# A change to a kernel

A Trainium2 kernel in raw Bass. Each change is traced through the code before it is run; then its result is given, and at the end why.

## The inputs

From the reference program:

~~~python
D_MODEL = 1024
BATCH = 1
SEQ = 512
DEPTH = 2
DEC_BATCH = 8
DEC_SEQ = 1
PAST_LEN = 1024
PAGE_SIZE = 128
HEAD_DIM = 64
A_HEADS = 4
A_KV_HEADS = 2
IDX_HEADS = 4
IDX_DIM = 64
TOPK_MAX = 256
B_HEADS = 4
C_HEADS = 4
D_HEADS = 4
D_GROUPS = 2
D_STATE = 128
D_CONV = 4
D_FF = 2816
FFN_CONV = 3
N_BRANCH = 4
ROPE_THETA = 10000.0
Q_BLOCK = 128
CHUNK = 128
EPS = 1e-6
NEG = -1e30
A_Q = A_HEADS * HEAD_DIM
A_KV = A_KV_HEADS * HEAD_DIM
A_IQ = IDX_HEADS * IDX_DIM
B_W = B_HEADS * HEAD_DIM
C_W = C_HEADS * HEAD_DIM
D_W = D_HEADS * HEAD_DIM
D_BC = D_GROUPS * D_STATE
D_CONV_CH = D_W + 2 * D_BC
IN_SPLITS = (A_Q, A_KV, A_KV, A_IQ, IDX_DIM, IDX_HEADS, B_W, B_W, B_W, C_W, C_W, C_W, C_HEADS, C_HEADS, C_W, D_W, D_CONV_CH, D_HEADS, N_BRANCH * D_MODEL)
IN_W = sum(IN_SPLITS)
kernel_name = 'hybrid_dsa_stickbreak_mlstm_ssd_convffn_step'
f32 = jnp.float32
~~~

The reference program's inputs, by name, type and shape:

~~~text
x_prompt: float32 [1, 512, 1024]
x_sample: float32 [8, 1, 1024]
cache_a_k: float32 [2, 80, 128, 2, 64]
cache_a_v: float32 [2, 80, 128, 2, 64]
cache_a_kidx: float32 [2, 80, 128, 64]
cache_b_k: float32 [2, 80, 128, 4, 64]
cache_b_v: float32 [2, 80, 128, 4, 64]
state_c_C: float32 [2, 8, 4, 64, 64]
state_c_n: float32 [2, 8, 4, 64]
state_c_m: float32 [2, 8, 4]
state_d_conv: float32 [2, 8, 3, 768]
state_d_ssm: float32 [2, 8, 4, 64, 128]
state_ffn_conv: float32 [2, 8, 2, 5632]
page_table: int32 [8, 8]
norm_mix_pre: float32 [2, 1024]
norm_mix_post: float32 [2, 1024]
w_in: float32 [2, 1024, 7760]
c_b_i: float32 [2, 4]
c_b_f: float32 [2, 4]
c_norm: float32 [2, 256]
d_conv_w: float32 [2, 4, 768]
d_conv_b: float32 [2, 768]
d_dt_bias: float32 [2, 4]
d_A_log: float32 [2, 4]
d_D: float32 [2, 4]
d_norm: float32 [2, 256]
w_br_a: float32 [2, 256, 1024]
w_br_b: float32 [2, 256, 1024]
w_br_c: float32 [2, 256, 1024]
w_br_d: float32 [2, 256, 1024]
w_out: float32 [2, 1024, 1024]
norm_ffn_pre: float32 [2, 1024]
norm_ffn_post: float32 [2, 1024]
ffn_up: float32 [2, 1024, 5632]
ffn_conv_w: float32 [2, 3, 5632]
ffn_conv_b: float32 [2, 5632]
ffn_down: float32 [2, 2816, 1024]
~~~

## The kernel

This version passes the check below. Parts that the changes do not touch are left out, as marked.

~~~python
import concourse.bass as bass
from concourse import mybir
from contextlib import ExitStack
L = 2
NPR = 512
NSM = 8
TOK = NPR + NSM
HALF = TOK // 2
DM = 1024
KD = DM // 128
DFF = 2816
JF = DFF // 128
NT = NPR // 128
PAGES = 8
PAST = 1024
POOL = 80
# ... lines 17 to 19 left out
RING = 4
SLOT = 8 * 128
# ... lines 22 to 26 left out
NPROJ = 29
IKD = 29
NF = 31
MERGED = 23
T_SM, T_AV, T_BV, T_CK, T_CV, T_XX, T_XB = -1, 0, 1, 3, 5, 7, 9
# ... lines 32 to 35 left out
NV = 268
# ... lines 37 to 48 left out
C_SIN = C_COS + TOK
NC_ = C_SIN + TOK
OFF = [0, 512, 896, 1152]
TRI_W = 1280
# ... lines 53 to 58 stand in the diff
        self.sem, self.per, self.n = sem, per, 0
    def nth(self, l, k):
        return self.sem, l * self.per + k + 1
    def all(self, l):
        return self.sem, (l + 1) * self.per
def trunk_kernel(nc, x_in, pages, consts, vecs, states, c_state, d_state, k_c, v_c,
# ... lines 65 to 73 left out
    with ctx:
        def sb(name, shape, dt=f32):
            return ctx.enter_context(nc.sbuf_tensor(name, shape, dt))
        signals = []
        def sig(name, per):
            s = Signal(ctx.enter_context(nc.semaphore(name)), per)
            signals.append((name, s))
            return s
# ... lines 82 to 87 stand in the diff
        WH = sb("WH", [128, 2, SLOT], f32r)
        WL = sb("WL", [128, 2, SLOT], f32r)
        T = sb("T", [128, 11 * NT * 128 - 4 * SLOT])
        R = sb("R", [128, RING, SLOT])
        S = sb("S", [128, 5, TOK])
        with nc.sbuf_tensor("B1", [128, TRI_W], f32) as B1, nc.sbuf_tensor("B2", [128, TRI_W], f32) as B2, \
                nc.sbuf_tensor("B3", [128, TRI_W], f32) as B3:
            pass
        XL = sb("XL", [128, KD, TOK], f32r)
        K = sb("K", [128, NC_])
        V = sb("V", [128, L, NV])
# ... lines 99 to 101 left out
        PT = sb("PT", [1, NSM * PAGES], mybir.dt.int32)
        DO = sb("DO", [128, 6, 11])
        FO = sb("FO", [128, 2 * JF, 10])
# ... lines 105 to 125 left out
        PS = ctx.enter_context(nc.psum_tensor("PS", [128, 8, 512], f32))
        def kc(col, n=128, p0=0, p1=128):
            return K[p0:p1, col:col + n]
        def pair(b):
            return PS[:, b:b + 2, 0:HALF]
        def halves(ap):
            return ap.rearrange("p (a t) -> p a t", a=2)
        def bblock(i, first=0):
            bank, col = ((4, 0), (5, 0), (6, 0), (6, 256))[i]
            return PS[:, bank, col + first:col + NPR - 128 * i]
        PTR = (B3[:, 512:1024], S[:, 4, 0:512])
        ident = kc(C_ID)
        eps = K[:, C_EPS:C_EPS + 1]
        one = K[:, C_ONE:C_ONE + 1]
        loaded = sig("inputs_loaded", 0)
        pt_loaded = sig("page_table_loaded", 0)
        st_loaded = sig("states_loaded", 3 * 16)
        slot_full = [sig(f"slot{i}_full", 0) for i in range(RING)]
        tile_used = sig("tile_used", NPROJ + 2 * NU + 40 + 8 + 44 + 22)
        xt_ready = sig("normalised_ready", 16)
# ... lines 146 to 153 stand in the diff
        sum_ready = sig("sum_of_squares_ready", 2)
        root_ready = sig("root_ready", 4)
        norm_out = sig("norm_applied", 32)
        proj_out = sig("projection_copied", NPROJ)
# ... lines 158 to 256 left out
        br_used = sig("branch_merged", 32)
        up_evac = sig("up_copied", 2 * JF)
        fcv = sig("ffn_conv_done", 2 * JF)
        gl_done = sig("gelu_done", JF)
        h_ready = sig("hidden_ready", JF)
        dn_done = sig("down_chunk_done", 8)
# ... lines 263 to 267 left out
        tiles_per = tile_used.per
        FIRST = {"K": CUT, "V": NPROJ + NU, "gate": NPROJ + 2 * NU, "out": NPROJ + 2 * NU + 40,
                 "up": NPROJ + 2 * NU + 48, "down": NPROJ + 2 * NU + 92}
        full_at, at = [], [0] * RING
        for l in range(L):
            for n in range(tiles_per):
                cache = CUT <= n < CUT + NU or FIRST["V"] <= n < FIRST["gate"]
                at[(l * tiles_per + n) % RING] += 32 if cache else 16
                full_at.append(at[(l * tiles_per + n) % RING])
        def slot(l, n):
            return R[:, (l * tiles_per + n) % RING, :]
        def proj(c):
            return c if c < CUT else c + NU
# ... lines 281 to 291 stand in the diff
            sp.dma_start(PT[:, :], pages).then_inc(pt_loaded.sem, 16)
            for dst, src in ((X[:, :, :], x_in), (K[:, :], consts), (V[:, :, :], vecs)):
                sp.dma_start(dst, src).then_inc(loaded.sem, 16)
            sp.wait_ge(pt_loaded.sem, 16)
            def room(l, n):
                m = l * tiles_per + n
                if m >= RING:
                    sp.wait_ge(tile_used.sem, m - RING + 1)
# ... lines 300 to 314 stand in the diff
                sp.dma_start(ST[:, :], states[l]).then_inc(st_loaded.sem, 16)
                sp.dma_start(CS[:, :, :, :], c_state[l]).then_inc(st_loaded.sem, 16)
# ... lines 317 to 326 stand in the diff
                    tile(l, FIRST["gate"] + 5 * d + 4, w_br[l, d], 1024)
                for d in range(KD):
                    tile(l, FIRST["out"] + d, w_out[l, d], 1024)
                for j in range(2 * JF):
                    tile(l, FIRST["up"] + j, w_up[l, j], 1024)
                for j in range(JF):
                    tile(l, FIRST["down"] + j, w_down[l, j], SLOT)
            sp.wait_ge(norm_out.sem, L * norm_out.per)
            sp.dma_start(y_out, X[:, :, :]).then_inc(stored.sem, 16)
            sp.wait_ge(stored.sem, N_STORES_UPTO[L])
        @block.tensor
# ... lines 338 to 365 stand in the diff
                    i = mm(PS[:, 4 + a, 0:HALF], kc(C_ONE), S[:, 2, a * HALF:(a + 1) * HALF], start=True, stop=True)
                i.then_inc(sum_ready.sem, 1)
            def norm_sum_chunks(l, j):
                for k in range(KD):
                    pe.wait_ge(*sq_ready.nth(l, 8 * j + k))
                    for a in range(2):
                        i = mm(PS[:, 4 + a, 0:HALF], kc(C_ONE), S[:, k % 2, a * HALF:(a + 1) * HALF],
                               start=k == 0, stop=k == KD - 1)
# ... lines 374 to 385 left out
            def cached_values(l, b):
                for u in range(UPS * b, UPS * b + UPS):
                    t = u - UPS * b
                    n = FIRST["V"] + u
                    pe.wait_ge(*full(l, n))
                    for jj in range(2):
                        j, v0 = 2 * t + jj, V_REC * jj
                        mm(PS[:, 3, 4 * b:4 * b + 4], slot(l, n)[:, v0:v0 + 128],
                           PA[:, 32 * j + 4 * b:32 * j + 4 * b + 4], start=j == 0, stop=j == 7,
                           skip_group_check=True)
                        for c in range(2):
                            o = 32 + 16 * c + 2 * b
                            ins = mm(PS[:, 3, o:o + 2], slot(l, n)[:, v0 + 128 + 128 * c:v0 + 256 + 128 * c],
                                     PA[:, 256 + 32 * j + 4 * b + 2 * c:256 + 32 * j + 4 * b + 2 * c + 2],
                                     start=False, stop=j == 7, skip_group_check=True)
                    ins.then_inc(tile_used.sem, 1)
            for l in range(L):
                norm_sum_chunks(l, 0)
# ... lines 404 to 410 stand in the diff
                    if i >= 2:
                        pe.wait_ge(*perm_used.nth(l, i - 2))
                    if i < 2:
                        pe.wait_ge(*root_ready.nth(l, 0))
                    for a in range(2):
                        if i < 5:
                            ins = mm(PS[:, 4 + 2 * (i % 2) + a, 0:HALF], kc(C_PERM),
                                     F[:, c, a * HALF:(a + 1) * HALF], start=True, stop=True)
                        else:
                            ins = mm(PS[:, 4 + 2 * (i % 2) + a, 0:HALF], kc((C_DUP1, C_DUP2)[i - 5], 128, 0, 64),
                                     F[0:64, c, a * HALF:(a + 1) * HALF], start=True, stop=True)
# ... lines 422 to 428 left out
                for u in range(NU):
                    b, t = divmod(u, UPS)
                    n = FIRST["K"] + u
                    pe.wait_ge(*full(l, n))
                    rec = slot(l, n).rearrange("p (j k c) -> p k j c", j=2, k=4)
                    bank, col = 4 + t // 2, 256 * (t % 2)
                    st = b == 0 and t % 2 == 0
                    end = b == NSM - 1
                    mm(PS[0:32, bank, col:col + 256], QI[:, b, :], rec[0:64, 3], start=st, stop=end,
                       skip_group_check=True)
                    mm(PS[32:64, bank, col:col + 256], QA[:, b, :], rec[:, 0], start=st, stop=end,
# ... lines 440 to 445 left out
                    for c in range(2):
                        ins = mm(PS[64:96, bank, col:col + 256], QB[:, c, b, :], rec[:, 1 + c],
                                 start=st and c == 0, stop=end and c == 1, skip_group_check=True)
                    ins.then_inc(tile_used.sem, 1)
                finish(mm(PS[0:32, 7, 0:8], K[64:68, C_AIW:C_AIW + 32], F[64:68, SM, NPR:TOK],
                          start=True, stop=True), sx_done)
                for c in range(CUT, NPROJ):
# ... lines 453 to 459 left out
                    elif c == CUT + 1:
                        for j in range(PAGES):
                            ins = nc.tensor.transpose(PS[:, 6, 32 * j:32 * j + 32], SF[64:96, 128 * j:128 * j + 128],
                                                      K[64:96, C_ID + 64:C_ID + 96])
                        finish(ins, sb_zt)
                    elif c == CUT + 4:
# ... lines 466 to 472 left out
                for bank, lo, hi in ((4, 0, 512), (5, 512, 1024), (7, 1024, 1025)):
                    ins = mm(PS[32:64, bank, 0:hi - lo], K[0:8, C_EB:C_EB + 32], T[0:8, lo:hi],
# ... lines 475 to 477 left out
                for j in range(PAGES):
                    nc.tensor.transpose(PS[:, 4, 32 * j:32 * j + 32], SF[32:64, 128 * j:128 * j + 128],
                                        K[32:64, C_ID + 32:C_ID + 64])
                finish(mm(PS[:, 7, 0:32], K[32:64, C_ONE:C_ONE + 128], DG[32:64, :], start=True, stop=True), sa_tr)
# ... lines 482 to 484 left out
                for i, (src, dst) in enumerate(TO_TM):
                    if i >= 4:
                        pe.wait_ge(*tm_ready.nth(l, i - 4))
                    pe.wait_ge(*(xbc_ready.nth(l, src - XX) if src >= XX else proj_out.nth(l, src)))
# ... lines 489 to 518 left out
                for s in range(8):
# ... lines 520 to 525 left out
                    bank = 2 * (s % 2)
# ... lines 527 to 545 left out
                for v in range(8):
# ... lines 547 to 576 left out
                    nb = 0 if v < 4 else c
# ... lines 578 to 608 left out
                for t in range(NT):
                    c, r0 = t // 2, 64 * (t % 2)
                    w = 128 * (t + 1)
                    for h in range(4):
# ... lines 613 to 615 left out
                        elif t:
# ... lines 617 to 673 left out
                pe.wait_ge(*xl_again.nth(l, 3))
                for d in range(KD):
                    nb = FIRST["gate"] + 5 * d + 4
                    for br, o in enumerate((AQ, BQ, CQ, DZ)):
# ... lines 678 to 684 stand in the diff
                        if q >= 2:
                            pe.wait_ge(*br_used.nth(l, q - 2))
                        for k in range(2):
                            for a in range(2):
                                ins = mm(PS[:, 4 + 2 * (q % 2) + a, 0:HALF],
# ... lines 690 to 723 stand in the diff
                                pe.wait_ge(*dn_done.nth(l, d))
                                pe.sem_inc(tile_used.sem, 1)
                        elif e == 7:
                            ins.then_inc(tile_used.sem, 1)
                norm_sum(l, 3)
        @block.scalar
        def _(act):
            A = nc.scalar.activation
            def do(ins, s=act_own):
                ins.then_inc(s.sem, 1)
                s.n += 1
                act.wait_ge(s.sem, s.n)
            stores = [0]
# ... lines 737 to 742 stand in the diff
                    if k >= 2:
# ... lines 744 to 756 stand in the diff
                    do(A(XH[:, k, :], S[:, k % 2, :], ACT.Copy), xh_ready)
            def root(l, j):
                act.wait_ge(*(sum_ready.nth(l, j // 2) if j % 2 else sq_summed.nth(l, 4 * j + 7)))
                do(A(halves(S[:, 3, :]), pair(4), ACT.Sqrt, bias=eps, scale=1.0 / DM), root_ready)
            for l in range(L):
                if l == 0:
                    squares(l, 0, lambda k: None)
                    split(l, 0)
                    split(l, 1)
                else:
                    squares(l, 0, lambda k: act.wait_ge(*norm_out.nth(l - 1, 24 + k)))
                root(l, 0)
# ... lines 769 to 771 left out
                for c in range(NPROJ):
                    act.wait_ge(*tile_done(l, proj(c)))
                    if c + 2 < NPROJ and c + 2 not in (CUT, CUT + 1):
# ... lines 775 to 780 stand in the diff
                        do(A(wide(SF[0:32, 0:1024]), PS[0:32, 4:6, :], ACT.Relu))
                        do(A(SF[0:32, 1024:1025], PS[0:32, 6, 0:1], ACT.Relu))
                        do(A(wide(SF[32:64, 0:1024]), PS[32:64, 4:6, :], ACT.Copy))
                        do(A(SF[32:64, 1024:1025], PS[32:64, 6, 0:1], ACT.Copy))
                        do(A(wide(SF[64:96, 0:1024]), PS[64:96, 4:6, :], ACT.Copy), sb_zc)
                    elif c == CUT:
                        act.wait_ge(*sx_done.nth(l, 1))
                        do(A(wide(T[0:8, 0:1024]), PS[0:8, 4:6, :], ACT.Copy))
                        do(A(T[0:8, 1024:1025], PS[0:8, 7, 0:1], ACT.Copy), sx_score)
                    elif c == CUT + 1:
                        act.wait_ge(*sb_zt.nth(l, 0))
                        do(A(S[:, 3, 0:256], PS[:, 6, 0:256], ACT.Copy))
# ... lines 793 to 795 left out
                    elif c == CUT + 6:
# ... lines 797 to 802 left out
                do(A(PA[:, 0:256], PS[:, 4, 0:256], ACT.Copy), sa_trc)
                if l:
                    act.wait_ge(stored.sem, N_STORES_UPTO[l - 1])
                for c in range(7):
                    if c < 6:
                        if c >= 2:
                            pass
                        else:
                            act.wait_ge(*rope_done.nth(l, 5))
                        do(A(S[:, c % 2, :], F[:, XX + c, :], ACT.Identity,
                             bias=V[:, l, V_DCB + c:V_DCB + c + 1],
                             scale=V[:, l, V_DCW + 4 * c + 3:V_DCW + 4 * c + 4]), cv_init)
                    if c >= 1:
                        act.wait_ge(*cv_done.nth(l, c - 1))
                        do(A(DO[:, c - 1, :], F[:, XX + c - 1, NPR - 3:TOK], ACT.Copy), cv_saved)
                        do(A(F[:, XX + c - 1, :], S[:, (c - 1) % 2, :], ACT.Silu), xbc_ready)
                for i, (src, dst) in enumerate(TO_TM):
                    act.wait_ge(*tm_done.nth(l, i))
                    src_t = PS[:, 4 + i % 4, :].rearrange("p (t c) -> p t c", c=128)
                    if dst == T_SM:
                        do(A(SMT[:, :, 48:64], src_t[:, :, 64:80], ACT.Copy), tm_ready)
                    else:
                        do(A(TM[:, dst, :, :], src_t, ACT.Copy), tm_ready)
# ... lines 826 to 829 left out
                do(A(NEGA[:, 4:8], V[:, l, V_AL:V_AL + 4], ACT.Exp), sm_ln)
                act.wait_ge(*sm_tr.nth(l, 0))
                do(A(SROW[0:96, :], PS[0:96, 5, :], ACT.Copy), sm_row)
                act.wait_ge(*sm_g.nth(l, 0))
                do(A(SROW[0:4, :], SROW[0:4, :], ACT.Copy, scale=-1.0))
                do(A(ML[:, :], MR[:, NPR - 1:NPR], ACT.Copy))
# ... lines 836 to 850 left out
                do(A(SS[:, 17, 0:2], V[:, l, V_SAL:V_SAL + 2], ACT.Exp), r_ln)
# ... lines 852 to 871 left out
                for v in range(8):
                    if v < 7:
                        decays(v + 1)
                    if v in (1, 3):
# ... lines 876 to 879 left out
                        do(A(S[:, 2, :], S[:, 1, :], ACT.Square), c_sq)
                        act.wait_ge(*c_sum.nth(l, c))
                        do(A(halves(S[:, 3, :]), pair(2), ACT.Sqrt, bias=eps, scale=1.0 / HD), c_root)
                for c in range(2):
                    act.wait_ge(*d_y.nth(l, c))
                    do(A(S[:, 2 + c, :], S[:, c, :], ACT.Square), d_sq)
                act.wait_ge(*d_sum.nth(l, 0))
                do(A(halves(S[:, 4, :]), pair(2), ACT.Sqrt, bias=eps, scale=1.0 / 256), d_root)
                do(A(PST[:, :], PS[:, 7, 0:386], ACT.Copy), pst_done)
# ... lines 889 to 897 left out
                for t in range(NT):
# ... lines 899 to 913 left out
                    if t % 2:
                        act.wait_ge(*pv_done.nth(l, t))
                        do(A(F[:, BQ + t // 2, 0:NPR], PS[:, 7, :], ACT.Copy), b_out)
# ... lines 917 to 920 left out
                    for h in range(4):
# ... lines 922 to 925 left out
                        do(A(PTR[h % 2][:, 0:w], PS[:, h % 2, 0:w], ACT.Copy), at_trc)
                    act.wait_ge(*at_pv.nth(l, 4 * t + 3))
                    do(A(F[:, AQ:AQ + 2, 128 * t:128 * t + 128],
# ... lines 929 to 934 stand in the diff
                        split(l, NPROJ + q + 2)
# ... lines 936 to 958 stand in the diff
                for j in range(JF):
                    for g in range(2):
# ... lines 961 to 968 stand in the diff
                            act.wait_ge(*norm_out.nth(l, 23))
                        do(A(halves(S[:, g, :]), pair(2 * (m % 4)), ACT.Copy))
                        do(A(FO[:, ch, :], S[:, g, NPR - 2:TOK], ACT.Copy))
                        if j:
                            act.wait_ge(*h_ready.nth(l, j - 1))
                        do(A(halves(S[:, 2 + g, :]), pair(2 * (m % 4)), ACT.Identity,
                             bias=V[:, l, V_FCB + ch:V_FCB + ch + 1],
                             scale=V[:, l, V_FCW + 3 * ch + 2:V_FCW + 3 * ch + 3]), up_evac)
                    act.wait_ge(*fcv.nth(l, 2 * j + 1))
# ... lines 978 to 984 stand in the diff
            def do(ins, s=dve_own):
                ins.then_inc(s.sem, 1)
                s.n += 1
                dve.wait_ge(s.sem, s.n)
            def tt(out, a, b, op, s=dve_own):
                do(v_.tensor_tensor(out, a, b, op), s)
            def stt(out, a, sc, b, o0, o1, s=dve_own):
                do(v_.scalar_tensor_tensor(out, a, sc, b, o0, o1), s)
            def ts(out, a, s1, s2, o0, o1, s=dve_own):
                do(v_.tensor_scalar(out, a, s1, s2, o0, o1), s)
# ... lines 995 to 1017 stand in the diff
                def rest(k):
                    dve.wait_ge(*xh_ready.nth(l, 4 * j + k))
                    tt(XL[:, k, :], S[:, k % 2, :], XH[:, k, :].bitcast(f32), ALU.subtract, norm_out)
                for k in range(KD):
                    if k >= 2:
                        rest(k - 2)
                    stt(S[:, k % 2, :], X[:, k, :], V[:, l, col + k:col + k + 1], RB[:, :], ALU.mult, ALU.mult,
                        xt_ready)
# ... lines 1026 to 1032 stand in the diff
                    stt(S[:, 4, :], F[:, out + k, :], V[:, l, col + k:col + k + 1], S[:, 3, :], ALU.mult, ALU.mult)
                    tt(X[:, k, :], X[:, k, :], S[:, 4, :], ALU.add, norm_out)
            for l in range(L):
                def vc(col, n=1, p0=0, p1=128):
                    return V[p0:p1, l, col:col + n]
                pre_norm(l, 0, V_NPRE)
                if l == 0:
                    split(l, 0)
                    split(l, 1)
                def rotate(i):
                    dve.wait_ge(*perm_done.nth(l, i))
                    if i < 5:
                        c = [AQ, AQ + 1, AK, IQ, IQ + 1][i]
                        tt(S[:, 0, :], F[:, c, :], kc(C_COS, TOK), ALU.mult)
                        tt(halves(S[:, 1, :]), pair(4 + 2 * (i % 2)), halves(kc(C_SIN, TOK)), ALU.mult, perm_used)
                        tt(F[:, c, :], S[:, 0, :], S[:, 1, :], ALU.add, rope_done)
                    elif i == 5:
                        tt(halves(S[:, 0, :]), pair(6), halves(kc(C_COS, TOK)), ALU.mult, perm_used)
                    else:
                        tt(halves(S[:, 1, :]), pair(4), halves(kc(C_SIN, TOK)), ALU.mult, perm_used)
                        tt(F[:, IKD, :], S[:, 0, :], S[:, 1, :], ALU.add, rope_done)
                for m in range(CUT):
                    if m >= 2:
                        split(l, m)
# ... lines 1057 to 1065 left out
                for h in range(4):
                    r0 = 64 * (h % 2)
                    do(v_.tensor_copy(place(QI[:, :, :], h), F[r0:r0 + 64, IQ + h // 2, NPR:TOK]))
                    do(v_.tensor_copy(place(QB[r0:r0 + 64, h // 2, :, :], h), F[r0:r0 + 64, BQ + h // 2, NPR:TOK]))
                    r0 = 64 * (h // 2)
                    do(v_.tensor_copy(place(QA[r0:r0 + 64, :, :], h), F[r0:r0 + 64, AQ + h % 2, NPR:TOK]),
                       q_pad if h == 3 else dve_own)
                split(l, CUT)
                split(l, CUT + 1)
                dve.wait_ge(*sx_done.nth(l, 0))
                stt(IWW[:, :], PS[0:32, 7, 0:8], 1.0 / 16, K[0:32, C_EM:C_EM + 8], ALU.mult, ALU.mult, sx_iw)
                dve.wait_ge(*sx_score.nth(l, 0))
                m = CUT + 2
                for k in range(TOPK_S // 8):
                    if k % 2 == 0 and m < NPROJ:
                        split(l, m)
# ... lines 1082 to 1090 left out
                while m < NPROJ:
                    split(l, m)
# ... lines 1093 to 1185 left out
                for s in range(8):
                    dve.wait_ge(*r_bc.nth(l, s))
                    bank = 2 * (s % 2)
# ... lines 1189 to 1215 left out
                for v in range(8):
# ... lines 1217 to 1225 left out
                    if v in (1, 3):
# ... lines 1227 to 1230 left out
                        do(v_.tensor_copy(S[:, 1, NPR:TOK], SS[:, 1, 8 * c:8 * c + 8]))
# ... lines 1232 to 1238 left out
                for c in range(2):
                    do(v_.tensor_copy(S[:, 4, NPR:TOK], SS[:, 2, 8 * c:8 * c + 8]))
# ... lines 1241 to 1278 left out
                dve.wait_ge(*tile_done(l, FIRST["V"] + NU - 1))
                tt(OS[:, :], OS[:, :], PS[:, 3, 0:32], ALU.add)
                for h in range(4):
                    r0 = 64 * (h // 2)
                    do(v_.tensor_copy(F[r0:r0 + 64, AQ + h % 2, NPR:TOK], OS[r0:r0 + 64, h:32:4]))
                for h in range(4):
                    r0, c = 64 * (h % 2), h // 2
                    do(v_.tensor_copy(F[r0:r0 + 64, BQ + c, NPR:TOK], PS[r0:r0 + 64, 3, 32 + 16 * c + h % 2:48 + 16 * c:2]),
                       sa_out if h == 3 else dve_own)
                dve.wait_ge(*at_pv.nth(l, 15))
                for k in range(4, KD):
                    stt(S[:, k % 2, :], X[:, k, :], V[:, l, V_NPRE + k:V_NPRE + k + 1], RB[:, :], ALU.mult, ALU.mult)
                    tt(XL[:, k, :], S[:, k % 2, :], XH[:, k, :].bitcast(f32), ALU.subtract, xl_again)
# ... lines 1292 to 1300 stand in the diff
                        dve.wait_ge(*(tile_done(l, FIRST["gate"] + 5 * d + 4) if br == 3
                                      else br_done.nth(l, 3 * d + br)))
                        p = pair(4 + 2 * (q % 2))
                        if br == 0:
                            tt(halves(F[:, MERGED + d, :]), halves(S[:, q % 4, :]), p, ALU.mult, br_used)
# ... lines 1306 to 1318 stand in the diff
                            w = vc(V_FCW + 3 * ch + k)
                            d = 2 - k
                            stt(y[:, d:NPR], u[:, 0:NPR - d], w, y[:, d:NPR], ALU.mult, ALU.add)
                            o = S_FC + 16 * ch + 8 * k
                            stt(y[:, NPR:TOK], ST[:, o:o + 8], w, y[:, NPR:TOK], ALU.mult, ALU.add,
# ... lines 1324 to 1329 stand in the diff
            g_ = nc.gpsimd
            def do(ins, s=pool_own):
                ins.then_inc(s.sem, 1)
                s.n += 1
                pool.wait_ge(s.sem, s.n)
# ... lines 1335 to 1339 left out
            for l in range(L):
# ... lines 1341 to 1345 left out
                for s in range(8):
# ... lines 1347 to 1349 left out
                    id8 = K[0:8, C_ID:C_ID + 8]
# ... lines 1351 to 1361 left out
                for v in range(8):
# ... lines 1363 to 1368 left out
                    src = TM[:, T_CV + c, :, r0:r0 + 64] if v < 4 else TM[:, T_XX + c, :, r0:r0 + 64]
                    for i in range(NT):
                        last = OFF[i] + NPR - 128 * i - 1
                        do(g_.tensor_copy(U4[:, v % 2, i:i + 1], E[:, last:last + 1]))
                    for i in range(NT):
                        do(g_.tensor_scalar(VU[:, v % 2, i, :], src[:, i, :], U4[:, v % 2, i:i + 1], None, ALU.mult),
# ... lines 1375 to 1387 left out
                for k in range(4):
                    rest = T[:, 0:TOK]
                    do(g_.tensor_scalar(rest, X[:, k, :], V[:, l, V_NPRE + k:V_NPRE + k + 1], None, ALU.mult))
                    do(g_.tensor_tensor(rest, rest, RB[:, :], ALU.mult))
                    do(g_.tensor_tensor(XL[:, k, :], rest, XH[:, k, :].bitcast(f32), ALU.subtract), xl_first)
# ... lines 1393 to 1397 left out
def kernel(**inputs):
# ... lines 1399 to 1404 left out
    arr["x"] = x.T.reshape(KD, 128, TOK).transpose(1, 0, 2)
# ... lines 1406 to 1419 left out
    def tiles(m, kk, nn):
        return m.reshape(L, kk, 128, nn, 128).transpose(0, 3, 2, 1, 4).reshape(L, nn, 128, kk * 128)
    arr["w_proj"] = tiles(wp, KD, NPROJ)
    wg = tiles(w[:, :, o_g:], KD, 32).reshape(L, 4, 8, 128, 1024).transpose(0, 2, 1, 3, 4)
    arr["w_gate"] = wg.reshape(L, 32, 128, 1024)
    ra = np.concatenate([64 * h + r(64) for h in (0, 2, 1, 3)])
    brs = [tiles(m, 2, KD) for m in (g["w_br_a"][:, ra], g["w_br_b"], g["w_br_c"], g["w_br_d"])]
    arr["w_br"] = np.concatenate(brs, 3)
# ... lines 1428 to 1434 stand in the diff
    def bcast(v):
        return np.broadcast_to(v[:, None, :], (L, 128, v.shape[1]))
    def heads(v):
        return np.repeat(v.reshape(L, 2, 2), 64, 2).transpose(0, 2, 1)
# ... lines 1439 to 1456 left out
    ka = g["cache_a_k"].reshape(L, POOL, 128, 128).transpose(0, 1, 3, 2)
    kb = g["cache_b_k"].reshape(L, POOL, 128, 2, 128).transpose(3, 0, 1, 4, 2)
    arr["k_c"] = np.concatenate([ka, kb[0], kb[1], np.concatenate([ki, np.zeros_like(ki)], 2)], 3)
    arr["v_c"] = np.concatenate([g["cache_a_v"].reshape(L, POOL, 128, 128),
                                 g["cache_b_v"].reshape(L, POOL, 128, 256)], 3)
# ... lines 1462 to 1473 left out
    for h in range(4):
        k_[[h, 32 + h], C_SEL + 128 * h:C_SEL + 128 * h + 128] = 1
        k_[h, C_SELP + 128 * (h // 2) + 64 * (h % 2):C_SELP + 128 * (h // 2) + 64 * (h % 2) + 64] = 1
        for what in range(3):
            col = C_SELS + 128 * (2 * what + h // 2) + 64 * (h % 2)
            k_[64 + 4 * (what + 1) + h, col:col + 64] = 1
# ... lines 1480 to 1487 left out
    pos = np.concatenate([r(NPR), np.full(NSM, PAST)]).astype(np.float32)
    ang = (inv[i % 32][:, None] * pos[None]).astype(np.float32)
    k_[:, C_COS:C_COS + TOK] = np.cos(ang)
    k_[:, C_SIN:C_SIN + TOK] = np.sin(ang) * np.where(i % 64 < 32, -1.0, 1.0)[:, None]
# ... lines 1492 to 1497 left out
    shapes = {"y_o": (128, KD, TOK), "ka_o": (L, 128, TOK), "va_o": (L, 128, TOK), "ki_o": (L, 64, TOK),
              "kb_o": (L, 128, 2, TOK), "vb_o": (L, 128, 2, TOK), "pc_o": (L, 128, 128), "pn_o": (L, 128, 2),
# ... lines 1500 to 1503 left out
    trunk_kernel(nc, *[dram(n) for n in ("x", "pages", "consts", "vecs", "states", "c_state", "d_state",
                                         "k_c", "v_c", "w_proj", "w_gate", "w_br", "w_out", "w_up", "w_down")],
# ... lines 1506 to 1538 left out
~~~

## The check

Each version is built for the chip and then run in the instruction-level simulator with its race detector on. The run must end, and the outputs must be finite and agree with the reference within bounds. A version can fail by a data race, a semaphore race, a deadlock, NaN or inf, wrong values, a read of memory that it has not written, or a refusal by the build. The simulator fills memory that was never written with NaN and refuses most reads of bytes that still belong to an earlier tile.

## Change 1, to the kernel above

~~~diff
--- before.py
+++ after.py
@@ -53,6 +53,11 @@
 K_REC, V_REC = 512, 384
 UPS = PAGES // 2
 NU = NSM * UPS
+NSPLIT = NPROJ + 32 + 8 + 44 + 22
+S_OUT, S_UP, S_DOWN = NPROJ + 32, NPROJ + 40, NPROJ + 84
+HI_OF = [15, 16, 17, 18, 19, 20, 9, 10]
+K_ORDER = [16, 17, 18, 19, 20] + list(range(16)) + [21]
+DOWN_END = [(JF * d + JF - 1) // 8 for d in range(KD)]
 CUT = 12
 class Signal:
     def __init__(self, sem, per):
@@ -82,6 +87,8 @@
         X = sb("X", [128, KD, TOK])
         XH = sb("XH", [128, KD, TOK], f32r)
         RB = sb("RB", [128, TOK])
+        with nc.sbuf_tensor("FR", [128, NF, TOK], f32r) as FR:
+            pass
         F = sb("F", [128, NF, TOK])
         with nc.sbuf_tensor("TM", [128, 11, NT, 128], f32) as TM:
             pass
@@ -146,8 +153,12 @@
         xh_ready = sig("leading_part_ready", 16)
         xl_first = sig("first_chunks_rest_part_ready_again", 4)
         xl_again = sig("rest_part_ready_again", 4)
-        w_hi = sig("weight_leading_part_ready", 105)
-        w_lo = sig("weight_rest_part_ready", 105)
+        w_hi = sig("weight_leading_part_ready", NSPLIT)
+        w_lo = sig("weight_rest_part_ready", NSPLIT)
+        mg_hi = sig("merged_leading_part_ready", KD)
+        mg_lo = sig("merged_rest_part_ready", KD)
+        hd_hi = sig("hidden_leading_part_ready", 2 * KD)
+        hd_lo = sig("hidden_rest_part_ready", 2 * KD)
         sq_ready = sig("squares_ready", 32)
         sq_added = sig("squares_added", 16)
         sq_summed = sig("squares_summed_by_pe", 16)
@@ -281,11 +292,22 @@
         def tile_done(l, n):
             return tile_used.nth(l, n)
         SPLIT = ([proj(c) for c in range(NPROJ)] + [FIRST["gate"] + 5 * (q // 4) + q % 4 for q in range(32)]
-                 + [FIRST["up"] + j for j in range(2 * JF)])
+                 + [FIRST["out"] + d for d in range(KD)] + [FIRST["up"] + j for j in range(2 * JF)]
+                 + [FIRST["down"] + t for t in range(JF)])
         split_no = {n: m for m, n in enumerate(SPLIT)}
+        def half(l, m):
+            return (l * NSPLIT + m) % 2
         def full(l, n):
             m = l * tiles_per + n
             return slot_full[m % RING].sem, full_at[m]
+        def by_act(u):
+            return u >= RING and u % 2 == 1
+        def cached(eng, l, n, u, rec, src):
+            eng.wait_ge(tile_used.sem, l * tiles_per + n - RING + 1)
+            for j in range(2):
+                pg = eng.value_load(PT[0:1, 2 * u + j:2 * u + j + 1], min_val=0, max_val=POOL - 1)
+                eng.dma_start(slot(l, n)[:, rec * j:rec * (j + 1)],
+                              src[l, bass.ds(pg, 1)].rearrange("o p c -> (o p) c")).then_inc(full(l, n)[0], 16)
         block = ctx.enter_context(nc.Block())
         @block.sync
         def _(sp):
@@ -300,15 +322,6 @@
             def tile(l, n, src, width):
                 room(l, n)
                 sp.dma_start(slot(l, n)[:, 0:width], src).then_inc(full(l, n)[0], 16)
-            def cached(l, what, rec, src):
-                for u in range(NU):
-                    n = FIRST[what] + u
-                    room(l, n)
-                    for j in range(2):
-                        pg = sp.value_load(PT[0:1, 2 * u + j:2 * u + j + 1], min_val=0, max_val=POOL - 1)
-                        sp.dma_start(slot(l, n)[:, rec * j:rec * (j + 1)],
-                                     src[l, bass.ds(pg, 1)].rearrange("o p c -> (o p) c"))\
-                          .then_inc(full(l, n)[0], 16)
             for l in range(L):
                 if l:
                     sp.wait_ge(stored.sem, N_STORES_UPTO[l - 1])
@@ -317,10 +330,13 @@
                 sp.dma_start(HS[:, :, :, :], d_state[l]).then_inc(st_loaded.sem, 16)
                 for c in range(CUT):
                     tile(l, proj(c), w_proj[l, c], 1024)
-                cached(l, "K", K_REC, k_c)
+                for u in range(NU):
+                    if not by_act(u):
+                        cached(sp, l, FIRST["K"] + u, u, K_REC, k_c)
                 for c in range(CUT, NPROJ):
                     tile(l, proj(c), w_proj[l, c], 1024)
-                cached(l, "V", V_REC, v_c)
+                for u in range(NU):
+                    cached(sp, l, FIRST["V"] + u, u, V_REC, v_c)
                 for d in range(KD):
                     for br in range(4):
                         tile(l, FIRST["gate"] + 5 * d + br, w_gate[l, 4 * d + br], 1024)
@@ -338,28 +354,26 @@
         def _(pe):
             pe.wait_ge(loaded.sem, 48)
             mm = nc.tensor.matmul
-            def dense(l, n, bank, rhs, blocks, first, last):
-                pe.wait_ge(*full(l, n))
-                w = slot(l, n)
-                for k, r in enumerate(blocks):
+            def block_split(w, k, hi, lo, bank, first, last):
+                for p, x in ((WH, hi), (WH, lo), (WL, hi)):
                     for a in range(2):
-                        i = mm(PS[:, bank + a, 0:HALF], w[:, k * 128:(k + 1) * 128],
-                               rhs(r)[:, a * HALF:(a + 1) * HALF],
-                               start=first and k == 0, stop=last and k == len(blocks) - 1)
+                        i = mm(PS[:, bank + a, 0:HALF], p[:, w, k * 128:(k + 1) * 128],
+                               x[:, a * HALF:(a + 1) * HALF], start=first and p is WH and x is hi,
+                               stop=last and p is WL)
                 return i
-            def dense_split(l, n, bank, norm=None):
+            def dense_split(l, n, bank, chunk, before=lambda k: None):
                 m = split_no[n]
                 pe.wait_ge(*w_hi.nth(l, m))
                 pe.wait_ge(*w_lo.nth(l, m))
                 for k in range(KD):
-                    if norm is not None:
-                        pe.wait_ge(*norm_out.nth(l, norm + k))
-                    for w, x in ((WH, XH), (WH, XL), (WL, XH)):
-                        for a in range(2):
-                            i = mm(PS[:, bank + a, 0:HALF], w[:, m % 2, k * 128:(k + 1) * 128],
-                                   x[:, k, a * HALF:(a + 1) * HALF], start=k == 0 and w is WH and x is XH,
-                                   stop=k == KD - 1 and w is WL)
+                    before(k)
+                    hi, lo = chunk(k)
+                    i = block_split(half(l, m), k, hi, lo, bank, k == 0, k == KD - 1)
                 i.then_inc(tile_used.sem, 1)
+            def x_parts(k):
+                return XH[:, k, :], XL[:, k, :]
+            def normed(l, j):
+                return lambda k: pe.wait_ge(*norm_out.nth(l, 8 * j + k))
             def norm_sum(l, j):
                 pe.wait_ge(*sq_added.nth(l, 8 * (j // 2) + 7))
                 for a in range(2):
@@ -404,7 +418,7 @@
                 def project(c):
                     if c >= 2:
                         pe.wait_ge(*proj_out.nth(l, c - 2))
-                    dense_split(l, proj(c), 2 * (c % 2), 0 if c == 0 else None)
+                    dense_split(l, proj(c), 2 * (c % 2), x_parts, *[normed(l, 0)] * (c == 0))
                 def partner(i):
                     c = [AQ, AQ + 1, AK, IQ, IQ + 1, SM, SM][i]
                     pe.wait_ge(*proj_out.nth(l, c))
@@ -678,7 +692,7 @@
                         q = 4 * d + br
                         if q >= 2:
                             pe.wait_ge(*g_sig.nth(l, q - 2))
-                        dense_split(l, nb - 4 + br, 2 * (q % 2))
+                        dense_split(l, nb - 4 + br, 2 * (q % 2), x_parts)
                     pe.wait_ge(*full(l, nb))
                     for br, o in enumerate((AQ, BQ, CQ, DZ)):
                         q = 4 * d + br
@@ -690,34 +704,48 @@
                                          slot(l, nb)[:, 256 * br + 128 * k:256 * br + 128 * k + 128],
                                          F[:, o + k, a * HALF:(a + 1) * HALF], start=k == 0, stop=k == 1)
                         finish(ins, tile_used if br == 3 else br_done)
-                pe.wait_ge(*br_used.nth(l, 31))
+                def merged(k):
+                    pe.wait_ge(*mg_hi.nth(l, k))
+                    pe.wait_ge(*mg_lo.nth(l, k))
                 for d in range(KD):
                     if d >= 2:
                         pe.wait_ge(*sq_ready.nth(l, 8 + d - 2))
                     else:
                         pe.wait_ge(*g_sig.nth(l, 30 + d))
-                    dense(l, FIRST["out"] + d, 2 * (d % 2), lambda r: F[:, MERGED + r, :], range(KD), True, True)\
-                        .then_inc(tile_used.sem, 1)
+                    dense_split(l, FIRST["out"] + d, 2 * (d % 2),
+                                lambda k: (FR[:, HI_OF[k], :], FR[:, MERGED + k, :]), *[merged] * (d == 0))
                 norm_sum(l, 1)
                 norm_sum_chunks(l, 2)
                 for j in range(2 * JF):
                     if j >= 4:
                         pe.wait_ge(*up_evac.nth(l, j - 4))
-                    dense_split(l, FIRST["up"] + j, 2 * (j % 4), 16 if j == 0 else None)
+                    dense_split(l, FIRST["up"] + j, 2 * (j % 4), x_parts, *[normed(l, 2)] * (j == 0))
                 for d in range(KD):
                     if d >= 2:
                         pe.wait_ge(*sq_ready.nth(l, 24 + d - 2))
                     else:
-                        pe.wait_ge(*up_evac.nth(l, 2 * JF - 1))
-                        pe.wait_ge(*h_ready.nth(l, JF - 1))
+                        pe.wait_ge(*up_evac.nth(l, 2 * JF - 4 + d))
                     for k in range(JF):
                         t, e = divmod(JF * d + k, 8)
                         n = FIRST["down"] + t
+                        m = S_DOWN + t
+                        q, bank = K_ORDER[k], 2 * (d % 2)
                         if e == 0 or k == 0:
                             pe.wait_ge(*full(l, n))
-                        for a in range(2):
-                            ins = mm(PS[:, 2 * (d % 2) + a, 0:HALF], slot(l, n)[:, 128 * e:128 * e + 128],
-                                     F[:, k, a * HALF:(a + 1) * HALF], start=k == 0, stop=k == JF - 1)
+                            pe.wait_ge(*w_hi.nth(l, m))
+                            pe.wait_ge(*w_lo.nth(l, m))
+                        if d == 0:
+                            pe.wait_ge(*h_ready.nth(l, q))
+                        if q < 2 * KD:
+                            if d == 0:
+                                pe.wait_ge(*hd_hi.nth(l, q))
+                                pe.wait_ge(*hd_lo.nth(l, q))
+                            ins = block_split(half(l, m), e, (XH, XL)[q // KD][:, q % KD, :], FR[:, q, :], bank, False,
+                                              False)
+                        else:
+                            for a in range(2):
+                                ins = mm(PS[:, bank + a, 0:HALF], slot(l, n)[:, 128 * e:128 * e + 128],
+                                         F[:, q, a * HALF:(a + 1) * HALF], start=k == 0, stop=k == JF - 1)
                         if k == JF - 1:
                             ins.then_inc(dn_done.sem, 1)
                             if e == 7:
@@ -737,6 +765,7 @@
             def store(dst, src):
                 act.dma_start(dst, src).then_inc(stored.sem, 16)
             act.wait_ge(loaded.sem, 48)
+            act.wait_ge(pt_loaded.sem, 16)
             def squares(l, j, before):
                 for k in range(KD):
                     before(k)
@@ -744,13 +773,13 @@
                         act.wait_ge(*sq_summed.nth(l, 8 * (j // 2) + k - 2))
                     do(A(S[:, k % 2, :], X[:, k, :], ACT.Square), sq_ready)
             def split(l, m):
-                if m < 105:
+                if m < NSPLIT:
                     act.wait_ge(*full(l, SPLIT[m]))
                     if m >= 2:
                         act.wait_ge(*tile_done(l, SPLIT[m - 2]))
                     elif l:
-                        act.wait_ge(*tile_done(l - 1, SPLIT[103 + m]))
-                    do(A(WH[:, m % 2, :], slot(l, SPLIT[m]), ACT.Copy), w_hi)
+                        act.wait_ge(*tile_done(l - 1, SPLIT[NSPLIT - 2 + m]))
+                    do(A(WH[:, half(l, m), :], slot(l, SPLIT[m]), ACT.Copy), w_hi)
             def leading(l, half):
                 for k in range(KD):
                     act.wait_ge(*xt_ready.nth(l, 8 * half + k))
@@ -775,6 +804,9 @@
                         split(l, c + 2)
                     do(A(halves(F[:, c, :]), pair(2 * (c % 2)), ACT.Copy), proj_out)
                     if c == CUT - 1:
+                        for u in range(NU):
+                            if by_act(u):
+                                cached(act, l, FIRST["K"] + u, u, K_REC, k_c)
                         split(l, CUT)
                         split(l, CUT + 1)
                         act.wait_ge(*sx_done.nth(l, 0))
@@ -929,6 +961,9 @@
                          PS[:, 2, 0:256].rearrange("p (c q) -> p c q", c=2), ACT.Copy), a_out)
                 split(l, NPROJ)
                 split(l, NPROJ + 1)
+                def merged_leading(k):
+                    act.wait_ge(*br_used.nth(l, 4 * k + 3))
+                    do(A(FR[:, HI_OF[k], :], F[:, MERGED + k, :], ACT.Copy), mg_hi)
                 for q in range(32):
                     act.wait_ge(*tile_done(l, FIRST["gate"] + 5 * (q // 4) + q % 4))
                     if q + 2 < 32:
@@ -936,23 +971,23 @@
                     if q >= 4:
                         act.wait_ge(*br_used.nth(l, q - 4))
                     do(A(halves(S[:, q % 4, :]), pair(2 * (q % 2)), ACT.Sigmoid), g_sig)
-                def evac(l, j, done, out):
-                    for d in range(KD):
-                        if d == KD - 1:
-                            for m in range(2):
-                                if j == 1:
-                                    split(l, 61 + m)
-                                elif l + 1 < L:
-                                    split(l + 1, m)
-                        act.wait_ge(*done(d))
-                        do(A(halves(F[:, out + d, :]), pair(2 * (d % 2)), ACT.Copy))
-                        if d >= 2:
-                            act.wait_ge(*sq_added.nth(l, 8 * (j // 2) + d - 2))
-                        else:
-                            act.wait_ge(*(br_used.nth(l, 31) if j == 1 else h_ready.nth(l, JF - 1)))
-                        do(A(halves(S[:, d % 2, :]), pair(2 * (d % 2)), ACT.Square), sq_ready)
-                    root(l, j)
-                evac(l, 1, lambda d: tile_done(l, FIRST["out"] + d), 0)
+                    if q % 4 == 1 and q > 4:
+                        merged_leading(q // 4 - 1)
+                split(l, S_OUT)
+                split(l, S_OUT + 1)
+                merged_leading(KD - 1)
+                def evac(l, j, d, out):
+                    do(A(halves(F[:, out + d, :]), pair(2 * (d % 2)), ACT.Copy))
+                    if d >= 2:
+                        act.wait_ge(*sq_added.nth(l, 8 * (j // 2) + d - 2))
+                    else:
+                        act.wait_ge(*(br_used.nth(l, 31) if j == 1 else h_ready.nth(l, JF - 1)))
+                    do(A(halves(S[:, d % 2, :]), pair(2 * (d % 2)), ACT.Square), sq_ready)
+                for d in range(KD):
+                    act.wait_ge(*tile_done(l, FIRST["out"] + d))
+                    split(l, S_OUT + d + 2)
+                    evac(l, 1, d, 0)
+                root(l, 1)
                 squares(l, 2, lambda k: act.wait_ge(*norm_out.nth(l, 8 + k)))
                 root(l, 2)
                 leading(l, 1)
@@ -961,8 +996,7 @@
                         m = 2 * j + g
                         ch = g * JF + j
                         act.wait_ge(*tile_done(l, FIRST["up"] + m))
-                        if m + 2 < 2 * JF:
-                            split(l, 61 + m + 2)
+                        split(l, S_UP + m + 2)
                         if m >= 2:
                             act.wait_ge(*fcv.nth(l, m - 2))
                         else:
@@ -978,7 +1012,19 @@
                     do(A(S[:, 4, :], S[:, 3, :], ACT.Gelu_apprx_tanh), gl_done)
                 store(fconv_o[l], FO[:, :, :])
                 store(fconv_s_o[l], ST[:, S_FC:S_FC + 4 * JF * 8])
-                evac(l, 3, lambda d: dn_done.nth(l, d), JF)
+                for k in range(2 * KD):
+                    act.wait_ge(*tile_done(l, FIRST["up"] + 2 * JF - 1))
+                    do(A((XH, XL)[k // KD][:, k % KD, :], F[:, k, :], ACT.Copy), hd_hi)
+                for t in range(JF):
+                    for d in range(KD):
+                        if DOWN_END[d] == t:
+                            act.wait_ge(*dn_done.nth(l, d))
+                            evac(l, 3, d, JF)
+                    if t + 2 < JF:
+                        split(l, S_DOWN + t + 2)
+                    elif l + 1 < L:
+                        split(l + 1, t + 2 - JF)
+                root(l, 3)
         @block.vector
         def _(dve):
             v_ = nc.vector
@@ -995,23 +1041,16 @@
             for t in (QI, QA, RT):
                 do(v_.memset(t[:], 0.0))
             dve.wait_ge(loaded.sem, 48)
-            def add_squares(l, j):
-                for k in range(KD):
-                    if k == KD - 1:
-                        for m in range(2):
-                            if j == 1:
-                                split(l, 61 + m)
-                            elif l + 1 < L:
-                                split(l + 1, m)
+            def add_squares(l, j, k):
                     dve.wait_ge(*sq_ready.nth(l, 8 * j + k))
                     if k == 0:
                         do(v_.tensor_copy(S[:, 2, :], S[:, 0, :]), sq_added)
                     else:
                         tt(S[:, 2, :], S[:, 2, :], S[:, k % 2, :], ALU.add, sq_added)
             def split(l, m):
-                if m < 105:
+                if m < NSPLIT:
                     dve.wait_ge(*w_hi.nth(l, m))
-                    tt(WL[:, m % 2, :], slot(l, SPLIT[m]), WH[:, m % 2, :].bitcast(f32), ALU.subtract, w_lo)
+                    tt(WL[:, half(l, m), :], slot(l, SPLIT[m]), WH[:, half(l, m), :].bitcast(f32), ALU.subtract, w_lo)
             def pre_norm(l, j, col):
                 dve.wait_ge(*root_ready.nth(l, j))
                 do(v_.reciprocal(RB[:, :], S[:, 3, :]))
@@ -1026,7 +1065,19 @@
                 rest(6)
                 rest(7)
             def post_norm(l, j, col, out):
-                add_squares(l, j)
+                if j == 1:
+                    for k in range(KD):
+                        split(l, S_OUT + k + 2)
+                        add_squares(l, j, k)
+                else:
+                    for t in range(JF):
+                        for k in range(KD):
+                            if DOWN_END[k] == t:
+                                add_squares(l, j, k)
+                        if t + 2 < JF:
+                            split(l, S_DOWN + t + 2)
+                        elif l + 1 < L:
+                            split(l + 1, t + 2 - JF)
                 dve.wait_ge(*root_ready.nth(l, j))
                 do(v_.reciprocal(S[:, 3, :], S[:, 3, :]))
                 for k in range(KD):
@@ -1292,9 +1343,14 @@
                 dve.wait_ge(stored.sem, N_STORES_MID[l])
                 split(l, NPROJ)
                 split(l, NPROJ + 1)
+                def merged_rest(k):
+                    dve.wait_ge(*mg_hi.nth(l, k))
+                    tt(FR[:, MERGED + k, :], F[:, MERGED + k, :], FR[:, HI_OF[k], :].bitcast(f32), ALU.subtract, mg_lo)
                 for d in range(KD):
-                    for m in range(4 * d + 2, min(4 * d + 6, 32)):
+                    for m in range(4 * d + 2, 4 * d + 6):
                         split(l, NPROJ + m)
+                        if m == 4 * d + 3 and d:
+                            merged_rest(d - 1)
                     for br in range(4):
                         q = 4 * d + br
                         dve.wait_ge(*g_sig.nth(l, q))
@@ -1306,13 +1362,13 @@
                         else:
                             tt(halves(S[:, 4, :]), halves(S[:, q % 4, :]), p, ALU.mult)
                             tt(F[:, MERGED + d, :], F[:, MERGED + d, :], S[:, 4, :], ALU.add, br_used)
+                merged_rest(KD - 1)
                 post_norm(l, 1, V_NPOST, 0)
                 pre_norm(l, 2, V_FPRE)
                 for j in range(JF):
                     for g in range(2):
                         m, ch = 2 * j + g, g * JF + j
-                        if m + 2 < 2 * JF:
-                            split(l, 61 + m + 2)
+                        split(l, S_UP + m + 2)
                         dve.wait_ge(*up_evac.nth(l, m))
                         u, y = S[:, g, :], S[:, 2 + g, :]
                         for k in range(2):
@@ -1324,6 +1380,9 @@
                                 fcv if k == 1 else dve_own)
                     dve.wait_ge(*gl_done.nth(l, j))
                     tt(F[:, j, :], S[:, 2, :], S[:, 4, :], ALU.mult, h_ready)
+                for k in range(2 * KD):
+                    dve.wait_ge(*hd_hi.nth(l, k))
+                    tt(FR[:, k, :], F[:, k, :], (XH, XL)[k // KD][:, k % KD, :].bitcast(f32), ALU.subtract, hd_lo)
                 post_norm(l, 3, V_FPOST, JF)
         @block.gpsimd
         def _(pool):
@@ -1428,7 +1487,7 @@
     arr["w_out"] = tiles(g["w_out"], KD, KD)
     up = tiles(g["ffn_up"], KD, 2 * JF).reshape(L, 2, JF, 128, 1024).transpose(0, 2, 1, 3, 4)
     arr["w_up"] = up.reshape(L, 2 * JF, 128, 1024)
-    dn = tiles(g["ffn_down"], JF, KD).reshape(L, KD, 128, JF, 128).transpose(0, 1, 3, 2, 4)
+    dn = tiles(g["ffn_down"], JF, KD).reshape(L, KD, 128, JF, 128).transpose(0, 1, 3, 2, 4)[:, :, K_ORDER]
     arr["w_down"] = dn.reshape(L, JF, 8, 128, 128).transpose(0, 1, 3, 2, 4).reshape(L, JF, 128, SLOT)
     def fm(v, n):
         return v.reshape(L, n, 128).transpose(0, 2, 1)
~~~

### Trace

1. Hunks in order:
   - Constants: NSPLIT, S_OUT, S_UP, S_DOWN, HI_OF, K_ORDER, DOWN_END.
   - FR is opened and closed just before F.
   - w_hi and w_lo are resized; four semaphores are new (mg_hi, mg_lo, hd_hi, hd_lo).
   - SPLIT gains out and down tiles; `half`, `by_act` and `cached` are new.
   - SP leaves some K pages to ACT.
   - PE: `dense` is replaced by `block_split`/`dense_split`; out and down use split operands.
   - ACT: page loads, `merged_leading`, new evac loops, hidden leading parts.
   - DVE: `merged_rest`, new post_norm loops, hidden rest parts.
   - Host: w_down is permuted by K_ORDER.

2. Counts. NSPLIT = 29+32+8+44+22 = 135, with S_OUT 61, S_UP 69, S_DOWN 113. ACT issues 0..28 for projections, 29..60 for gates, 61 and 62 after the gate loop, 63..70 in the out loop, 71..114 in the up loop, and 115..134 in the down loop. Each index occurs once. DVE issues the same sequence: `range(4 * d + 2, 4 * d + 6)` at d=7 ends with m=32, 33, which are S_OUT and S_OUT+1. The `.nth` values l*135+m+1 therefore match.

3. Does the odd 135 break the WH/WL alternation between layers? half(1,0) = 135%2 = 1. The wait is `tile_done(l - 1, SPLIT[NSPLIT - 2 + m])`, SPLIT[133], and half(0,133) = 1. For m=1 both are 0. The tile waited for is the last reader of that half. The parameter `half` of `leading` shadows the function only where it is not called.

4. FR occupies the same shape and place as F, so the footprint does not grow. FR chunks are written as f32r by ACT Copy or DVE subtract before PE reads them; the subtract is in place, element for element. Its two inputs and the output all start at partition 0.

5. Does HI_OF overwrite live data? It names 9, 10 and 15..20. The branch matmuls read AQ, BQ, CQ, DZ, whose chunk numbers are left out. The out evacuation writes F 0..7, clear of HI_OF and of MERGED 23..30. ACT's write waits `br_used.nth(l, 4 * k + 3)`, which DVE raises only after `dve.wait_ge(stored.sem, N_STORES_MID[l])`, so stores counted there are finished. The printed lines show no clash.

6. Merge schedule, first trip. ACT at q=5 issues split(NPROJ+7), the sigmoid, then `merged_leading(0)`, waiting br_used(3). DVE's d=0 trip needs splits up to m=5, issued by ACT at q=3, so it finishes. DVE at d=1 does m=6 and 7, issued at q=4 and q=5, then waits mg_hi(0). No cycle. Last trip: DVE waits w_hi of S_OUT before handling q=28..31. ACT reaches S_OUT after q=31, which needs br_used(27), gate 31 (g_sig 29, w_lo 60); all come earlier. Only then does ACT wait br_used(31) for k=7.

7. Out matmuls. d=0 waits mg_hi and mg_lo for every k. d=1 follows on the same PE queue. PSUM pairs 0–1 and 2–3 are freed by g_sig 30 and 31, then by sq_ready(8+d-2), raised by ACT after its last read of the pair. ACT's split(S_OUT+d+2) waits tile_done of out d, already met. `*[merged] * (d == 0)` unpacks one or no callback.

8. Hidden parts. ACT writes XH (k<8) and XL (k from 8 to 15) after tile_done of the last up tile, so PE has finished reading both. It reads F[:, k], k≤15; at j=21 ACT waited h_ready(20). DVE subtracts after hd_hi, and PE waits hd_hi and hd_lo at d=0. The next layer's XH writes follow dn_done(7) on ACT, and XL writes follow xh_ready.

9. Down order. K_ORDER has 5+16+1 = 22 entries. k=0 gives q=16, a direct matmul with start; k=21 gives q=21 with stop; `block_split` between uses False, False. Host axis 2 is JF after the transpose, so position k holds block K_ORDER[k]. PE waits full, w_hi and w_lo at each tile's first use, so tile_used covers ACT's and DVE's reads of the slot. Banks 0–1 were last used by up 40 and banks 2–3 by up 41, and the waits are `up_evac.nth(l, 2 * JF - 4 + d)`, that is 40 and 41. The PSUM page's rule on a bank shared by two engines, in the Trainium skill, is met: ACT's remaining up reads are in banks 4–7. Evacuation writes F 22..29, clear of q 0..21.

10. Down progress. DOWN_END = 2, 5, 8, 10, 13, 16, 19, 21. At t=2 ACT waits dn_done(0), block 21 in tile 2, whose split was issued at t=0. PE's d=2 begins at block 44, tile 5, needing sq_ready(24) from that evac; tile 5's split follows at t=3. DVE adds before its split at the same t, as ACT does. evac(2) at t=8 needs the first sq_added of j=3, given by DVE at t=2. Last: t=20 issues split(1,0), waiting down tile 20 and the next layer's first load, which needs down tile 18 and layer 0's stores, whose visible issues come earlier on ACT. t=21 does evac(7), then split(1,1).

11. Page loads on ACT. `act.wait_ge(pt_loaded.sem, 16)` precedes them. u=5 is tile 17, slot 1 in layer 0; it waits tile_used ≥ 14, so tile 13 in that slot is consumed. Slot counters then get increments from two queues. The DMA page of the Trainium skill warns that two DMAs in flight on one semaphore can satisfy a wait early. Here a slot's next load waits for tile_used of its previous tile, which PE raises after the full count. The two halves of one tile are waited for together at +32.

12. Does ACT blocking through u=31 stall PE? That wait needs K tile u=27. Projection copies 0..11 are already issued, rotations belong to DVE, and even pages to SP. The splits of CUT come after the K tiles in PE order. PE lines 422–428 and 440–445 are left out; the visible ones need nothing later from ACT.

13. Weighing. No fault was found in the traced hunks. The riskiest access is the in-place overwrite of hidden chunks with XH/XL reused as leading parts, closed by `act.wait_ge(*tile_done(l, FIRST["up"] + 2 * JF - 1))` and the hd waits. The unseen chunk numbers leave some doubt. The forecast is a pass.

Verdict before the run: it passes the check (chance of passing: 84 in 100).

### Result

The version passed the check.

## Why change 1 passed

A near version failed with a data race:

~~~text
RaceCondition: Single-core race (core 0)
WRITE(WH) without proper synchronization with prior op READ(WH) which is DVE instruction #981, but this WRITE is only synchronized with DVE instructions through #979.
Prior Instruction I-27485 : DVE TensorTensor wait:S[weight_leading_part_ready]>=135 out=[dt.float32r@WL_set:[[2048, 128], [1, 1024]]] in=[dt.float32@R_set+2048:[[4096, 128], [1, 1024]], dt.float32@WH_set:[[2048, 128], [1, 1024]]] op=AluOpType.subtract  update:S[weight_rest_part_ready]++1
[cut]
~~~

From that version to this one:

~~~diff
--- before.py
+++ after.py
@@ -296,4 +296,6 @@
                  + [FIRST["down"] + t for t in range(JF)])
         split_no = {n: m for m, n in enumerate(SPLIT)}
+        def half(l, m):
+            return (l * NSPLIT + m) % 2
         def full(l, n):
             m = l * tiles_per + n
@@ -367,5 +369,5 @@
                     before(k)
                     hi, lo = chunk(k)
-                    i = block_split(m % 2, k, hi, lo, bank, k == 0, k == KD - 1)
+                    i = block_split(half(l, m), k, hi, lo, bank, k == 0, k == KD - 1)
                 i.then_inc(tile_used.sem, 1)
             def x_parts(k):
@@ -739,5 +741,5 @@
                                 pe.wait_ge(*hd_hi.nth(l, q))
                                 pe.wait_ge(*hd_lo.nth(l, q))
-                            ins = block_split(m % 2, e, (XH, XL)[q // KD][:, q % KD, :], FR[:, q, :], bank, False,
+                            ins = block_split(half(l, m), e, (XH, XL)[q // KD][:, q % KD, :], FR[:, q, :], bank, False,
                                               False)
                         else:
@@ -778,5 +780,5 @@
                     elif l:
                         act.wait_ge(*tile_done(l - 1, SPLIT[NSPLIT - 2 + m]))
-                    do(A(WH[:, m % 2, :], slot(l, SPLIT[m]), ACT.Copy), w_hi)
+                    do(A(WH[:, half(l, m), :], slot(l, SPLIT[m]), ACT.Copy), w_hi)
             def leading(l, half):
                 for k in range(KD):
@@ -1049,5 +1051,5 @@
                 if m < NSPLIT:
                     dve.wait_ge(*w_hi.nth(l, m))
-                    tt(WL[:, m % 2, :], slot(l, SPLIT[m]), WH[:, m % 2, :].bitcast(f32), ALU.subtract, w_lo)
+                    tt(WL[:, half(l, m), :], slot(l, SPLIT[m]), WH[:, half(l, m), :].bitcast(f32), ALU.subtract, w_lo)
             def pre_norm(l, j, col):
                 dve.wait_ge(*root_ready.nth(l, j))
~~~

The easiest place to break was the seam between layers in the two-half weight buffers. NSPLIT is 29+32+8+44+22 = 135, an odd count. Layer 0's last split, m=134, uses half 134%2 = 0; m=133 uses half 1.

In this version `return (l * NSPLIT + m) % 2` gives layer 1's m=0 half 1. Its wait `act.wait_ge(*tile_done(l - 1, SPLIT[NSPLIT - 2 + m]))` names SPLIT[133], the last tile that used half 1. PE increments `tile_used` for that tile only after waiting on its `w_lo`, so DVE's read of that WH half is finished as well.

The near version used `m % 2`. Layer 1's m=0 then wrote half 0 while still waiting only for SPLIT[133], whereas half 0 held split 134. The message fits: the prior read is the DVE subtract with `weight_leading_part_ready` at 135, which is 0*135+134+1, split 134 of layer 0. The unsynchronised write to WH is likely ACT's Copy for layer 1's first split; the cut message does not name it. The deciding rule, that a write must be synchronised with the earlier reads of the same bytes on other engines, comes from the message and the code.

The trace in hindsight. The forecast was right, and step 3 decided it: half(1,0) = 135%2 = 1, matched to SPLIT[133], with m=1 on half 0 matched to SPLIT[134]. Recounted, both hold. The counts of step 2, DOWN_END in step 10 and K_ORDER's 22 entries in step 9 also recount correctly. Step 5 rested on left-out chunk numbers for AQ, BQ, CQ and DZ, and step 12 partly on left-out PE lines. The pass settles, for the simulator, the HI_OF overlap doubt, the ACT page loads and the down-loop progress; a run on a chip is not run.

To carry over. When a change alters how many items per layer pass through a two-half buffer, check whether the count is odd, and check that the half index and the wait on the earlier reader name the same half across the layer seam.
